# A change to a kernel

A Trainium2 kernel in raw Bass. Each change is traced through the code before it is run; then its result is given, and at the end why.

## The inputs

From the reference program:

~~~python
D_MODEL = 1024
BATCH = 1
SEQ = 256
DEPTH = 2
N_HEADS_A = 8
HEAD_DIM_A = 64
KV_LATENT = 256
IDX_HEADS = 8
IDX_DIM = 64
TOPK_MAX = 256
Q_BLOCK = 128
SSM_D_INNER = 1024
SSM_HEADS = 16
SSM_HEAD_DIM = SSM_D_INNER // SSM_HEADS
SSM_GROUPS = 2
SSM_STATE = 128
SSM_CONV = 4
SSM_CHUNK = 128
SC_WIDTH = D_MODEL
SC_CONV = 3
D_FF = -(-8 * D_MODEL // (3 * 256)) * 256
EPS = 1e-6
A_SIZES = (N_HEADS_A * HEAD_DIM_A, KV_LATENT, IDX_HEADS * IDX_DIM, IDX_DIM, IDX_HEADS)
B_SIZES = (SSM_D_INNER, SSM_D_INNER + 2 * SSM_GROUPS * SSM_STATE, SSM_HEADS)
D_IN_EVEN = sum(A_SIZES) + sum(B_SIZES)
D_OUT_EVEN = N_HEADS_A * HEAD_DIM_A + SSM_D_INNER
DEPTH_2 = 1
NORM_EPS = 1e-6
HG_HEADS = 4
HG_KDIM = 128
HG_VDIM = 128
HG_CHUNK = 64
HG_WIDTH = HG_HEADS * HG_KDIM
ATT_GROUPS = ((128, 1), (512, 4), (2048, 16))
ATT_N_GROUPS = 3
ATT_HEADS_PER_GROUP = 4
ATT_HEAD_DIM = 64
ATT_BLOCK = 128
ATT_WIDTH = ATT_N_GROUPS * ATT_HEADS_PER_GROUP * ATT_HEAD_DIM
PEER_HEADS = 8
def setup_inputs(seed=0):
    out = dict(first_inputs(seed))
    for name, value in second_inputs(seed + 1).items():
        if name != "x":
            out[name + "_2"] = value
    return out
def setup_inputs(seed=0):
    import zlib
    import numpy as np
    out = dict(_drawn_inputs(seed))
    spreads = {}
    factors = {'l0_kv_norm': 4.246,
     'l1_ffn_norm': 2.712,
     'norm1_g_2': 2.761,
     'hg_norm_g_2': 13.186,
     'hg_lb_logits_2': 43.493,
     'q_norm_g_2': 6.319,
     'k_norm_g_2': 25.147,
     'norm2_g_2': 24.288}
    for name, (base, spread) in spreads.items():
        noise = np.random.default_rng([zlib.crc32(name.encode()), seed]).standard_normal(out[name].shape)
        drawn = base * np.exp(spread * noise) if base else spread * noise
        out[name] = __import__('jax').numpy.asarray(drawn.astype(out[name].dtype))
    for name, factor in factors.items():
        out[name] = (out[name] * factor).astype(out[name].dtype)
    return out
~~~

## The kernel

This version passes the check below. Parts that the changes do not touch are left out, as marked.

~~~python
from contextlib import ExitStack
import concourse.bass as bass
import numpy as np
from concourse import mybir
ALU = mybir.AluOpType
ACT = mybir.ActivationFunctionType
AX = mybir.AxisListType
F32 = mybir.dt.float32
F32R = mybir.dt.float32r
U32 = mybir.dt.uint32
P = 128
S = 256
NT = S // P
D = 1024
# ... lines 15 to 18 left out
UNIT = 1024
SLOTS = 4
HALF = UNIT // 2
HSLOTS = 4
# ... lines 23 to 32 left out
PEER_H, PEER_K, NKEYS = 8, 16, 128
GATED = 48
EARLY = NKEYS - GATED
BUILD_ITERS = 4
BUILD_UNITS = GATED // BUILD_ITERS
PICKED = 32
T = S - PICKED
LANES = P // PICKED
FETCH = 3
# ... lines 42 to 173 left out
    used, full, at = [0] * 8, [0] * 8, {}
    for name, bank, iters in bank_turns():
        at[name] = (bank, used[bank], full[bank])
# ... lines 177 to 181 left out
def build(nc, stream, x, vec, row, row2, kv_w, br_w, key_w, u_rows, v_rows, gain_row, spill, out):
# ... lines 183 to 187 left out
    with ctx:
        ring = sb("ring", [P, SLOTS, UNIT])
        X = sb("X", [P, NT, D])
        XN = sb("XN", [P, NT, D])
        w_hi, w_lo = sb("w_hi", [P, HSLOTS, HALF], F32R), sb("w_lo", [P, HSLOTS, HALF], F32R)
# ... lines 193 to 215 left out
        stat = sb("stat", [P, 8])
        gstat = sb("gstat", [P, 16])
        att = sb("att", [P, 12])
        mx8 = sb("mx8", [P, 8])
# ... lines 220 to 281 left out
        keys = arena[:, ARENA - UNIT:ARENA]
        assert b.at <= ARENA - UNIT
# ... lines 284 to 295 left out
        CW = c.take(256)
# ... lines 297 to 300 left out
        SEL = c.take(NT * 3 * P, "p (n w c) -> p n w c", n=NT, w=3)
# ... lines 302 to 304 left out
        copies = arena[:, NKEYS * T:NKEYS * T + D]
        fetched = arena[:, NKEYS * T + D:NKEYS * T + (1 + FETCH) * D].rearrange("p (b f) -> p b f", b=FETCH)
        assert NKEYS * T + (1 + FETCH) * D <= ARENA
        expert_sum = copies
        pick_index = rows[:, 0:PICKED].bitcast(U32)
        pick_gate = rows[:, PICKED:2 * PICKED]
        pick_act = rows[:, 2 * PICKED:3 * PICKED]
        pick_weight = rows[:, 3 * PICKED:4 * PICKED]
        pick_rms = rows[:, 4 * PICKED:4 * PICKED + 1]
        last_tokens = slice(P - PICKED, P)
        index_f = CAND[:, 0:P]
        index_u = CW[:, 0:P].bitcast(U32)
# ... lines 317 to 326 left out
        loaded = [sem(f"unit_in_slot{s}") for s in range(SLOTS)]
        split = [sem(f"unit_of_slot{s}_split") for s in range(SLOTS)]
        rounded = sem("halves_rounded")
        first_split = sem("first_halves_split")
# ... lines 331 to 338 left out
        def ev(name):
            if name not in events:
                events[name] = sem(name)
            return events[name]
        def number(phase, e, i=0, k=1, more=0):
            p = PHASES[phase]
            return k * (p.first + e) + more if isinstance(i, int) and i == 0 else \
                i * (k * p.units) + (k * (p.first + e) + more)
        def slot(phase, e):
            return (PHASES[phase].first + e) % SLOTS
        def turn_of(phase, e, i=0, more=0):
            p = PHASES[phase]
            return (p.first + e) // SLOTS + more if isinstance(i, int) and i == 0 else \
                i * (p.units // SLOTS) + ((p.first + e) // SLOTS + more)
        def unit_in(phase, e, i=0):
            return loaded[slot(phase, e)], turn_of(phase, e, i, 1) * 16
        def half_rounded(phase, e, i, k):
            return rounded, number(phase, e, i, 2, k + 1)
        def half_split(phase, e, i, k):
            return (split[slot(phase, e)], turn_of(phase, e, i, 1)) if k else (first_split, number(phase, e, i, 1, 1))
        def unit_used(phase, e, i=0):
            return halves_used, number(phase, e, i, 2, 2)
        def half_slot(phase, e, k):
            return (2 * (PHASES[phase].first + e) + k) % HSLOTS
# ... lines 363 to 396 left out
        def over_chunks(eng, name, chunks, m, up, body, chain=None, per=0, second=None):
# ... lines 398 to 423 left out
        def of_heads(v, i):
            return v.rearrange("p (n f) -> p n f", f=head_group(i)[2])
        DIL_WIDTHS = [GROUPS * P * (i % NT + 1) for i in range(NT * 4)]
        block = ctx.enter_context(nc.Block())
        @block.sync
        def _(sp):
# ... lines 430 to 435 stand in the diff
                    .then_inc(ev(f"spilled{n % STAGED}"), 16)
            def back_one(n):
                sp.dma_start(back[:, n % BACK, :], spill[n]).then_inc(ev(f"back{n % BACK}_in"), 16)
            for p in PHASES.values():
                if p.iters == 1:
                    for e in range(p.units):
                        if p.first + e >= SLOTS:
                            sp.wait_ge(split[slot(p.name, e)], turn_of(p.name, e))
                        sp.dma_start(ring[:, slot(p.name, e), :], stream[p.first + e]) \
                            .then_inc(loaded[slot(p.name, e)], 16)
                    if p.name == "l0_index":
                        sp.dma_start(kvw, kv_w).then_inc(ev("kv_w_loaded"), 16)
                elif p.name == "peer_build":
                    for n in range(GATED):
                        i, e = n // BUILD_UNITS, n % BUILD_UNITS
                        sp.wait_ge(split[slot(p.name, e)], turn_of(p.name, e, i))
                        sp.dma_start(ring[:, slot(p.name, e), :], stream[p.first + n]) \
                            .then_inc(loaded[slot(p.name, e)], 16)
                        if n >= SPILL_LAG:
                            spill_one(n - SPILL_LAG)
                    for n in range(GATED - SPILL_LAG, GATED):
                        spill_late.append(n)
                elif p.name == "peer_rest":
                    for b in range(STAGED):
                        sp.wait_ge(ev(f"spilled{b}"), 16 * (GATED // STAGED))
                    sp.wait_ge(*full("G3", GROUPS_OF_4 // 4 - 1))
                    for n in range(GATED):
                        i, e = n // 4, n % 4
                        sp.wait_ge(split[slot(p.name, e)], turn_of(p.name, e, i))
                        sp.dma_start(ring[:, slot(p.name, e), :], stream[p.first + n]) \
                            .then_inc(loaded[slot(p.name, e)], 16)
# ... lines 467 to 469 left out
                        elif n > SLOTS and n - SLOTS + BACK - 1 < GATED:
                            sp.wait_ge(ev("reweighed"), n - SLOTS)
                            back_one(n - SLOTS + BACK - 1)
                elif p.name == "peer_late":
                    for n in range(EARLY):
                        i, e = n // 4, n % 4
                        sp.wait_ge(split[slot(p.name, e)], turn_of(p.name, e, i))
                        sp.dma_start(ring[:, slot(p.name, e), :], stream[p.first + n]) \
                            .then_inc(loaded[slot(p.name, e)], 16)
                        if spill_late:
                            spill_one(spill_late.pop(0))
                else:
                    with sp.Fori(0, p.iters) as i:
                        for e in range(p.units):
                            sp.wait_ge(split[slot(p.name, e)], turn_of(p.name, e, i))
# ... lines 485 to 490 stand in the diff
                sp.dma_start(out[t * P:(t + 1) * P, h * HALF:(h + 1) * HALF],
                             X[:, t, h * HALF:(h + 1) * HALF]).then_inc(stored, 16)
            sp.wait_ge(stored, 16 * 4)
        @block.gpsimd
        def _(pool):
            chain = Chain(pool, pool_chain)
# ... lines 497 to 499 left out
            pool.dma_start(rows[:], row.partition_broadcast(P)).then_inc(ev("rows_loaded"), 16)
# ... lines 501 to 506 left out
            chain(nc.gpsimd.memset(block64[64:128, 64:128], 1.0))
            chain(nc.gpsimd.memset(lower, 0.0))
            chain(nc.gpsimd.memset(lowerm, 0.0))
            chain(nc.gpsimd.affine_select(lower, lower, [[-1, 2 * P]], ALU.is_ge, -BIG, P, 1))
            chain(nc.gpsimd.affine_select(lowerm, lowerm, [[-1, 2 * P]], ALU.is_ge, -BIG, P, 1))
            chain(nc.gpsimd.tensor_scalar(lowerm, lowerm, -BIG, None, ALU.add))
# ... lines 513 to 520 stand in the diff
                                            w_hi[:, hs, :].bitcast(F32), ALU.subtract) \
                        .then_inc(split[slot(phase, e)] if k else first_split, 1)
            def fetch(s):
                if s == 0:
                    pool.wait_ge(ev("copies_made"), 1)
                    pool.wait_ge(ev("pick_index_in"), 16 * LANES)
                if s >= FETCH:
                    pool.wait_ge(ev("pick_used"), s - FETCH + 1)
                k = s % PICKED
                nc.gpsimd.indirect_dma_start(fetched[:, s % FETCH, :], None, (u_rows if s < PICKED else v_rows),
                                             bass.IndirectOffsetOnAxis(pick_index[:, k:k + 1], 0)) \
                    .then_inc(ev(f"fetched{s % FETCH}"), 16)
            def make_selector():
                pool.wait_ge(ev("copies_made"), 1)
                chain(nc.gpsimd.memset(selector[:], 0.0))
                into = selector[:, P - PICKED:P]
                for g in range(LANES):
                    chain(nc.gpsimd.tensor_tensor(into, into, ident[:, g * PICKED:(g + 1) * PICKED], ALU.add))
                pool.sem_inc(ev("selector_made"), 1)
            for p in PHASES.values():
                if p.name in ("peer_late", "peer_rest"):
                    continue
                if p.name == "peer_build":
                    begun = 0
                    for n in range(GATED):
                        split_unit(p.name, n % BUILD_UNITS, n // BUILD_UNITS)
# ... lines 547 to 555 left out
                    for s in range(begun, 2 * PICKED):
                        fetch(s)
                elif p.iters == 1:
                    for e in range(p.units):
                        split_unit(p.name, e)
                        if p.name == "l2_gates" and e == 12:
# ... lines 562 to 570 stand in the diff
                    pool.wait_ge(ev("x_final"), NT)
                    pool.dma_start(keys, key_w).then_inc(ev("keys_loaded"), 16)
        @block.tensor
        def _(pe):
            mm = nc.tensor.matmul
            def transposes(name, blocks):
# ... lines 577 to 580 left out
            def norm(n):
# ... lines 582 to 584 left out
                for j in range(4):
# ... lines 586 to 588 left out
                    transposes(f"hT{n}_{j}", [X[:, t, cc * P:(cc + 1) * P] for cc in (2 * j, 2 * j + 1)
# ... lines 590 to 598 left out
            def weights(phase, e, k, cols):
                hs = half_slot(phase, e, k)
                return w_hi[:, hs, cols], w_lo[:, hs, cols]
            def feature(dst, phase, e, i=0, after=None, between=None):
                for half in range(2):
                    pe.wait_ge(*half_split(phase, e, i, half))
                    for c in range(4):
# ... lines 606 to 610 left out
                        last = passes(dst, weights(phase, e, half, slice(c * P, (c + 1) * P)),
# ... lines 612 to 615 left out
            def feature_apart(dst, phase, e, i=0, after=None, n=S):
                for half in range(2):
                    pe.wait_ge(*half_split(phase, e, i, half))
                    for c in range(4):
# ... lines 620 to 622 left out
                        high, low = weights(phase, e, half, slice(c * P, (c + 1) * P))
# ... lines 624 to 627 left out
            def token(names, phase, e):
                for name in names:
                    pe.wait_ge(*before_turn(name))
                for u in range(2):
                    for half in range(2):
                        pe.wait_ge(*half_split(phase, e + u, 0, half))
                        for c in range(2):
                            k = 4 * u + 2 * half + c
                            for t in range(NT):
                                cols = slice(t * P, (t + 1) * P)
                                last = passes(bank(names[t])[:, 0:256],
                                              weights(phase, e + u, half, slice(c * 256, (c + 1) * 256)),
                                              (h_hi[:, k, cols], h_lo[:, k, cols]), k == 0, k == KC - 1, swap=True)
                        last.then_inc(halves_used, 1)
            def rows_product(n, phase, e, lhs, first, final, i=0, after=None, opens=False, between=None):
                for h in range(2):
# ... lines 644 to 651 left out
                    for t in range(NT):
                        cols = slice(t * P, (t + 1) * P)
                        last = passes(bank(f"{n}_{2 * t + h}")[:], weights(phase, e, h, slice(0, HALF)),
# ... lines 655 to 680 left out
            def mixer0():
# ... lines 682 to 693 left out
                def index_logits(j):
# ... lines 695 to 697 left out
                    for n, h in enumerate(heads):
                        half = slice(64 * (h % 2), 64 * (h % 2) + 64)
# ... lines 700 to 710 left out
                def values_of_latents(t):
                    pe.wait_ge(*before_turn(f"V{t}"))
                    for k in range(2):
                        last = mm(bank(f"V{t}")[:], CT[:, k, t * P:(t + 1) * P],
                                  kvw[:, UNIT + k * 512:UNIT + (k + 1) * 512], start=(k == 0), stop=(k == 1))
# ... lines 716 to 934 left out
            def mixer2():
# ... lines 936 to 960 left out
                def query_sums():
                    pe.wait_ge(ev("qk_sq"), 6)
                    pe.wait_ge(*before_turn("ssqq"))
                    halves = block64.rearrange("p (a b) -> p a b", b=64)[:, :, 0]
# ... lines 965 to 1103 left out
            def experts():
# ... lines 1105 to 1125 left out
                for phase, at in (("peer_early0", 0), ("peer_early1", PHASES["peer_early0"].iters)):
                    with pe.Fori(0, PHASES[phase].iters) as i:
                        for q in range(4):
                            pe.wait_ge(*before_turn(f"early{q}", i + at))
# ... lines 1130 to 1173 left out
                pe.wait_ge(ev("pick_used"), 2 * PICKED)
# ... lines 1175 to 1202 left out
        def _(act):
            A = nc.scalar.activation
            chain = Chain(act, scalar_chain)
            def round_unit(phase, e, i=0, halves=range(2)):
                act.wait_ge(*unit_in(phase, e, i))
                for k in halves:
                    if not isinstance(i, int) or 2 * (PHASES[phase].first + e) + k >= HSLOTS:
                        act.wait_ge(halves_used, number(phase, e, i, 2, k + 1 - HSLOTS))
# ... lines 1211 to 1216 left out
            def root(n):
                act.wait_ge(ev("mean_sq"), NTH[n] + 1)
                A(stat[:, 4:6], stat[:, 2:4], ACT.Sqrt).then_inc(ev("rms"), 1)
# ... lines 1220 to 1230 left out
            def norm_final():
                high(5, "final_norm")
                for t in range(NT):
                    A(XN[:, t, :], X[:, t, :], ACT.Square, accum_out=gstat[:, t:t + 1]).then_inc(ev("final_ssq"), 1)
                follow("l2_token", 0)
                for t in range(NT):
                    act.wait_ge(ev("x_final"), t + 1)
                    act.wait_ge(ev("final_ssq"), t + 1)
                    A(XN[:, t, :], X[:, t, :], ACT.Square, accum_out=gstat[:, 2 + t:3 + t]).then_inc(ev("final_ssq"), 1)
# ... lines 1240 to 1253 left out
            def square(t):
                A(XN[:, t, :], X[:, t, :], ACT.Square, accum_out=stat[:, t:t + 1]).then_inc(ev("ssq"), 1)
            def attention_step(name, i, lg, pt, widths):
                n = len(widths)
                if i < n:
                    act.wait_ge(ev(f"{name}_max"), i + 1)
                    A(lg[:, i % 2, 0:widths[i]], lg[:, i % 2, 0:widths[i]], ACT.Exp, bias=att[:, i % 4:i % 4 + 1],
                      accum_out=att[:, 4 + i % 4:5 + i % 4]).then_inc(ev(f"{name}_weights"), 1)
# ... lines 1262 to 1268 left out
            def mixer0():
# ... lines 1270 to 1292 left out
                for t in range(NT):
                    act.wait_ge(*unit_used("l0_index", 7))
                    A(XE[:, t * KV:(t + 1) * KV], bank(f"ckv{t}")[:, 0:KV], ACT.Square,
                      accum_out=gstat[:, t:t + 1]).then_inc(ev("latent_ssq"), 1)
# ... lines 1297 to 1386 left out
                def gate(n):
                    t, h = n // 2, n % 2
                    act.wait_ge(*unit_used("l0_z", KC - 1))
                    if h == 0:
                        A(Z[:, t, 0:512], bank(f"z_{n}")[:], ACT.Silu,
                          scale=stat[:, 6 + t:7 + t]).then_inc(*frees(f"z_{n}"))
                    else:
                        A(bank(f"z_{n}")[:], bank(f"z_{n}")[:], ACT.Silu,
                          scale=stat[:, 6 + t:7 + t]).then_inc(ev("z_gate"), 1)
                def group_sums(h):
                    for t in range(NT):
                        act.wait_ge(ev("y_gated"), 2 * h + t + 1)
                        A(XT[:, t, h * 512:(h + 1) * 512], XN[:, t, h * 512:(h + 1) * 512], ACT.Square,
                          accum_out=gstat[:, 2 * h + t:2 * h + t + 1]).then_inc(ev("y_ssq"), 1)
# ... lines 1401 to 1463 left out
            def mixer2():
# ... lines 1465 to 1467 left out
                for k in range(4):
                    act.wait_ge(*unit_used("l2_token", KC - 1))
                    A(VT[:, k // 2, (k % 2) * 512:(k % 2 + 1) * 512], bank(f"tok_{k}")[:],
                      ACT.Copy, scale=stat[:, 6 + k // 2:7 + k // 2]).then_inc(*frees(f"tok_{k}"))
# ... lines 1472 to 1474 left out
                for t in range(NT):
                    A(VT[:, t, 1024:1280], bank(f"tok{4 + t}")[:, 0:256], ACT.Copy,
                      scale=stat[:, 6 + t:7 + t]).then_inc(*frees(f"tok{4 + t}"))
# ... lines 1478 to 1523 left out
                def decay_exp(j):
                    half = slice(512 * (j % 2), 512 * (j % 2 + 1))
# ... lines 1526 to 1570 left out
            def experts():
# ... lines 1572 to 1582 left out
                for j in range(8):
                    if j < 4:
                        act.wait_ge(ev("h_scaled"), j + 1)
                        A(h_hi[:, 2 * j:2 * j + 2, :], bank(f"hT6_{j}")[:].rearrange("p (c t) -> p c t", t=S),
                          ACT.Copy).then_inc(ev("scaled_high"), 1)
                    act.wait_ge(*full(f"ps{j}"))
                    h0 = 4 * (j % 4 // 2)
                    A(PS[:, j // 4, h0:h0 + 4, j % 2, :], bank(f"ps{j}")[:].rearrange("p (h c) -> p h c", c=NKEYS),
                      ACT.Copy).then_inc(*frees(f"ps{j}"))
# ... lines 1592 to 1621 stand in the diff
                        if u == after:
                            act.wait_ge(ev("top_diff"), t + 1)
                            A(TS[:, t, :, :], TS[:, t, :, :], ACT.Exp,
                              scale=stat[:, 6 + t:7 + t]).then_inc(ev("top_exp"), 1)
                    if u == before_last:
                        for t in range(NT):
# ... lines 1628 to 1631 left out
                activated(EARLY - 1)
# ... lines 1633 to 1636 left out
                act.wait_ge(ev("pick_index_in"), 16 * LANES)
                act.wait_ge(ev("pick_gate_in"), 16 * LANES)
# ... lines 1639 to 1659 left out
                def late_step(n):
                    phase, at = ("peer_late", n) if n < EARLY else ("peer_rest", n - EARLY)
                    nxt = n + 1
                    act.wait_ge(*(unit_used(phase, at % 4 - 1, at // 4) if at else
                                  unit_used("peer_build", BUILD_UNITS - 1, BUILD_ITERS - 1) if n == 0 else
                                  unit_used("peer_late", 3, EARLY // 4 - 1)))
                    if nxt >= EARLY:
                        act.wait_ge(ev("reweighed"), nxt - EARLY + 1)
                    A(A_hi[:, nxt % 2, 0:T], chunk(GATED + nxt if nxt < EARLY else nxt - EARLY),
                      ACT.Copy).then_inc(ev("late_high"), 1)
                    follow(phase, at % 4, at // 4)
                for n in range(NKEYS - 1):
                    late_step(n)
                    if n == PICK_UNITS[PICKED - 21] + 1:
                        act.wait_ge(ev("pick_used"), PICKED)
# ... lines 1675 to 1677 left out
            chain(A(att[:, 0:1], ones[:, 0:1], ACT.Sqrt))
# ... lines 1679 to 1700 left out
        def _(dve):
            V = nc.vector
            chain = Chain(dve, vector_chain)
            def low_part(n, gain, nth):
                for j in range(4):
                    dve.wait_ge(ev("h_high"), 4 * (nth - 1) + j + 1)
                    for c in range(2):
                        ins = V.scalar_tensor_tensor(h_lo[:, 2 * j + c, :], bank(f"hT{n}_{j}")[:, c * S:(c + 1) * S],
                                                     vcol(gain, 2 * j + c), h_hi[:, 2 * j + c, :].bitcast(F32),
                                                     ALU.mult, ALU.subtract)
                    ins.then_inc(*((ev("query_low"), 1) if n == 6 else frees(f"hT{n}_{j}")))
            def norm_final(nth):
                low_part(5, "final_norm", nth)
                dve.wait_ge(ev("final_gain_loaded"), 16)
                for t in range(NT):
                    dve.wait_ge(ev("final_ssq"), NT)
                    V.tensor_tensor(X[:, t, :], X[:, t, :], final_gain, ALU.mult).then_inc(ev("x_final"), 1)
# ... lines 1718 to 1722 left out
                for t in range(NT):
                    V.tensor_scalar(X[:, t, :], X[:, t, :], gstat[:, 8 + t:9 + t], None, ALU.mult)
# ... lines 1725 to 1730 left out
                chain(V.tensor_tensor(stat[:, 6:8], gstat[:, 12:14], gstat[:, 8:10], ALU.mult))
                chain(V.tensor_tensor(stat[:, 4:6], stat[:, 6:8], stat[:, 6:8], ALU.mult))
                for t in range(NT):
                    ins = V.tensor_scalar(diag[:, t * P:(t + 1) * P], ident[:], stat[:, 6 + t:7 + t], None, ALU.mult)
                ins.then_inc(ev("diag"), 1)
            def norm_late(n, gain, nth):
                low_part(n, gain, nth)
                dve.wait_ge(ev("ssq"), NT * (NTH[n] + 1))
                V.tensor_scalar(stat[:, 2:4], stat[:, 0:2], 1.0 / D, EPS, ALU.mult, ALU.add).then_inc(ev("mean_sq"), 1)
                dve.wait_ge(ev("rms"), NTH[n] + 1)
                V.reciprocal(stat[:, 6:8], stat[:, 4:6]).then_inc(ev("inverse_rms"), 1)
# ... lines 1742 to 1747 left out
                V.memset(mx8[:], 0.0).then_inc(*frees(f"rb{n}"))
            def rescaled(n, gain):
                dve.wait_ge(ev("query_low"), 4)
                for j in range(4):
# ... lines 1752 to 1754 left out
                    ins.then_inc(ev("h_scaled"), 1)
                for j in range(4):
                    pair = slice(2 * j, 2 * j + 2)
                    dve.wait_ge(ev("scaled_high"), j + 1)
                    V.tensor_tensor(h_lo[:, pair, :], bank(f"hT{n}_{j}")[:].rearrange("p (c t) -> p c t", t=S),
                                    h_hi[:, pair, :].bitcast(F32), ALU.subtract).then_inc(*frees(f"hT{n}_{j}"))
            def add_to_residual(n, phase, e, i=0):
                for h in range(2):
                    dve.wait_ge(halves_used, number(phase, e, i, 2, h + 1))
                    for t in range(NT):
                        cols = slice(h * 512, (h + 1) * 512)
                        k = 2 * t + h
                        if n in SCALED_SUMS:
                            V.scalar_tensor_tensor(X[:, t, cols], bank(f"acc{n}_{k}")[:], stat[:, 6 + t:7 + t],
                                                   X[:, t, cols], ALU.mult, ALU.add).then_inc(*frees(f"acc{n}_{k}"))
                        else:
                            V.tensor_tensor(X[:, t, cols], X[:, t, cols], bank(f"acc{n}_{k}")[:],
# ... lines 1772 to 1794 left out
            def mixer0():
# ... lines 1796 to 1930 left out
                def gate(n):
# ... lines 1932 to 1936 left out
                    else:
                        dve.wait_ge(ev("z_gate"), t + 1)
                        V.tensor_tensor(y_of(n), y_of(n), bank(f"z_{n}")[:], ALU.mult).then_inc(ev("y_gated"), 1)
                        V.memset(mx8[:, 4 * t:4 * t + 4], 0.0).then_inc(*frees(f"z_{n}"))
# ... lines 1941 to 1951 left out
                def low_attended(j):
                    high, low = ((A_hi[:], A_lo[:]), (h_hi[:, 2:4, :], h_lo[:, 2:4, :]))[j]
                    dve.wait_ge(ev("oT_high"), j + 1)
                    V.tensor_tensor(low, bank(f"oT{j}")[:].rearrange("p (c t) -> p c t", t=S), high.bitcast(F32),
                                    ALU.subtract).then_inc(*frees(f"oT{j}"))
# ... lines 1957 to 2038 left out
            def split_product(q, event):
                chain(V.tensor_copy(A_hi[:, q % 2, :], PR[:, q % 2, :]))
                V.tensor_tensor(A_lo[:, q % 2, :], PR[:, q % 2, :], A_hi[:, q % 2, :].bitcast(F32),
                                ALU.subtract).then_inc(ev(event), 1)
            def ffn(n, name):
                def body(phase, e, q, turn, i, j):
# ... lines 2045 to 2055 left out
                    V.tensor_tensor(A_lo[:, q % 2, :], up[:, 0:S], A_hi[:, q % 2, :].bitcast(F32),
                                    ALU.subtract).then_inc(*frees(f"{name}_up{q % 2}"))
                over_chunks(dve, name, FC, 4, 2, body, chain, 4)
                add_to_residual(n, f"{name}_tail", PHASES[f"{name}_tail"].units - 1)
            def short_conv():
                def body(phase, e, q, turn, i, j):
# ... lines 2062 to 2075 left out
                    V.tensor_tensor(A_lo[:, q % 2, :], gate, A_hi[:, q % 2, :].bitcast(F32),
                                    ALU.subtract).then_inc(*frees(f"sc_gate{q}"))
                over_chunks(dve, "sc", KC, 2, 3, body, chain, 6)
                add_to_residual(2, "sc_tail", PHASES["sc_tail"].units - 1)
            def mixer2():
# ... lines 2081 to 2089 left out
                chain(V.tensor_tensor(lbt[:, 0:4], l0, lbt[:, 16:20], ALU.subtract))
                V.tensor_tensor(lbt[:, 4:8], l1, lbt[:, 16:20], ALU.subtract).then_inc(ev("lb_diff"), 1)
# ... lines 2092 to 2099 left out
                V.memset(mx8[:], 0.0).then_inc(*frees("rb5"))
# ... lines 2101 to 2119 left out
                for t in range(NT):
                    dve.wait_ge(*full(f"same{t}"))
                    w, at = (t + 1) * P, t * GROUPS * P
                    lo = slice(P, 2 * P) if t == 0 else slice(0, 2 * P)
# ... lines 2124 to 2132 left out
                V.tensor_tensor(ch(HG), ch(HS)[:, :, HG_C - 1:HG_C].broadcast_to([P, 16, HG_C]), ch(HS),
                                ALU.subtract).then_inc(ev("hg_sums"), 1)
# ... lines 2135 to 2156 left out
                for n in (1, 2):
                    dve.wait_ge(*read_out(f"kv{n - 1}"))
                    dve.wait_ge(*full(f"kv{n}"))
                    for h in range(HG_H):
                        cols = slice(h * P, (h + 1) * P)
# ... lines 2162 to 2166 left out
                for t in range(NT):
                    ins = V.tensor_scalar(qn[:, 12 * t:12 * t + 12], bank("ssqq")[:, 12 * t:12 * t + 12],
                                          stat[:, 4 + t:5 + t], None, ALU.mult)
# ... lines 2170 to 2174 left out
                for t in range(NT):
                    chain(V.tensor_scalar(qn[:, 12 * t:12 * t + 12], qn[:, 12 * t:12 * t + 12],
                                          stat[:, 6 + t:7 + t], None, ALU.mult))
# ... lines 2178 to 2193 left out
                for i in range(NT * 4 + 2):
# ... lines 2195 to 2208 left out
                    if i in (2, 3):
                        half = slice((i - 2) * 512, (i - 1) * 512)
# ... lines 2211 to 2217 left out
                for j in range(4):
                    c2 = slice(2 * j, 2 * j + 2)
# ... lines 2220 to 2226 left out
                    V.tensor_tensor(h_lo[:, c2, :], mg[:, c2, :], h_hi[:, c2, :].bitcast(F32),
                                    ALU.subtract).then_inc(ev("merged"), 1)
# ... lines 2229 to 2231 left out
            def experts():
                chain(V.tensor_copy(iota16, iota128[:, 0:16]))
                emitted = []
                def summed_early(n):
                    for u in range(len(emitted), min(len(emitted) + n, EARLY)):
                        phase, at = ("peer_early0", 0) if u < EARLY - 8 else ("peer_early1", EARLY - 8)
                        dve.wait_ge(*unit_used(phase, u % 4, (u - at) // 4))
# ... lines 2239 to 2244 stand in the diff
                        for k in range(2):
                            dve.wait_ge(*read_out(f"ps{4 * t + 2 * (h // 4) + k}"))
                            s, v = PS[:, t, h, k, :], T16[:, t, h, k, :]
                            at = ((t * PEER_H + h) * 2 + k) * 16
                            idx = I16[:, at:at + 16].bitcast(U32)
                            chain(V.max(v[:, 0:8], s))
# ... lines 2251 to 2265 left out
                    chain(V.tensor_copy(SEL[:, t, 2, 0:PEER_H], TS[:, t, :, 0]))
                    V.tensor_tensor(TS[:, t, :, :], TS[:, t, :, :],
                                    SEL[:, t, 2, 0:PEER_H].unsqueeze(2).broadcast_to([P, PEER_H, 16]),
                                    ALU.subtract).then_inc(ev("top_diff"), 1)
                    half = slice(t * 256, (t + 1) * 256)
# ... lines 2271 to 2283 left out
                    for k in range(2):
                        for n in range(4):
                            two = slice(2 * n, 2 * n + 2)
# ... lines 2287 to 2293 left out
                            chain(V.tensor_reduce(SEL[:, t, k, 32 * n:32 * n + 32], chosen, AX.X, ALU.add))
                            summed_early(1)
                for t in range(NT):
                    dve.wait_ge(ev("top_exp"), t + 1)
                    chain(V.tensor_reduce(PF[:, 0, 0:PEER_H], TS[:, t, :, :], AX.X, ALU.add))
                    chain(V.reciprocal(PF[:, 1, 0:PEER_H], PF[:, 0, 0:PEER_H]))
                    V.tensor_tensor(SEL[:, t, 2, :].rearrange("p (h c) -> p h c", h=PEER_H), TS[:, t, :, :],
                                    PF[:, 1, 0:PEER_H].unsqueeze(2).broadcast_to([P, PEER_H, 16]),
                                    ALU.mult).then_inc(ev("chosen"), 1)
                    dve.wait_ge(ev("chosen"), t + 1)
# ... lines 2304 to 2309 stand in the diff
                chain(V.tensor_copy(iota, iota128[:]))
                dve.wait_ge(ev("copies_in"), 16 * (1 + 2 * LANES))
                V.scalar_tensor_tensor(copies, copies, pick_rms, fetched[:, 0, :], ALU.mult,
                                       ALU.mult).then_inc(ev("copies_made"), 1)
                def pick(s):
                    b = fetched[:, s % FETCH, :]
                    k = s % PICKED
                    if s == 0:
                        dve.wait_ge(ev("copies_made"), 1)
                    if s == PICKED:
                        dve.wait_ge(ev("pick_gelu"), 1)
                        dve.wait_ge(ev("pick_gate_in"), 16 * LANES)
                        chain(V.tensor_tensor(pick_weight, pick_act, pick_gate, ALU.mult))
                    dve.wait_ge(ev(f"fetched{s % FETCH}"), 16 * (s // FETCH + 1))
                    if s < PICKED:
                        ins = V.scalar_tensor_tensor(b, b, 1.0, copies, ALU.mult, ALU.mult,
                                                     accum_out=pick_act[:, k:k + 1])
                    elif s == PICKED:
                        dve.wait_ge(ev("pick_used"), PICKED)
# ... lines 2329 to 2370 left out
                V.memset(mx8[:], 0.0).then_inc(*frees("iota"))
# ... lines 2372 to 2376 left out
                def split_unit(phase, e, i=0):
                    for k in range(2):
                        hs = half_slot(phase, e, k)
                        dve.wait_ge(*half_rounded(phase, e, i, k))
                        V.tensor_tensor(w_lo[:, hs, :], ring[:, slot(phase, e), k * HALF:(k + 1) * HALF],
                                        w_hi[:, hs, :].bitcast(F32), ALU.subtract) \
                            .then_inc(split[slot(phase, e)] if k else first_split, 1)
                def low(n):
                    dve.wait_ge(ev("late_high"), n + 1)
                    V.tensor_tensor(A_lo[:, n % 2, 0:T], chunk(GATED + n if n < EARLY else n - EARLY),
                                    A_hi[:, n % 2, 0:T].bitcast(F32), ALU.subtract).then_inc(ev("late_act"), 1)
# ... lines 2388 to 2394 left out
                split_unit("peer_late", 0)
                low(0)
                summed_build(GROUPS_OF_4 - 1)
                split_unit("peer_late", 1)
                for n in range(NKEYS):
                    if n + 1 < NKEYS:
                        low(n + 1)
                    if n in (EARLY - 4, EARLY - 3):
                        reweigh(n + 4 - EARLY)
                    if n >= EARLY and n - EARLY + 2 < GATED:
                        reweigh(n - EARLY + 2)
                    if n + 2 < NKEYS:
                        at = n + 2 - EARLY
                        if at < 0:
                            split_unit("peer_late", (n + 2) % 4, (n + 2) // 4)
                        else:
                            split_unit("peer_rest", at % 4, at // 4)
# ... lines 2412 to 2422 left out
                for k in (0, 2, 1, 3):
                    t, cols = k // 2, slice(k % 2 * HALF, (k % 2 + 1) * HALF)
                    dve.wait_ge(*full(f"picked_rows{k}"))
                    V.tensor_tensor(X[:, t, cols], X[:, t, cols], bank(f"picked_rows{k}")[:],
# ... lines 2427 to 2443 left out
def _features(w):
    n = w.shape[1] // P
    return w.reshape(KC, P, n, P).transpose(2, 1, 0, 3).reshape(n, P, UNIT)
def _tokens(w):
    n = w.shape[1] // 256
    return w.reshape(2, 4, P, n, 256).transpose(3, 0, 2, 1, 4).reshape(2 * n, P, UNIT)
def _rows(w):
    return w.reshape(-1, P, UNIT)
# ... lines 2452 to 2515 left out
~~~

## The check

Each version is built for the chip and then run in the instruction-level simulator with its race detector on. The run must end, and the outputs must be finite and agree with the reference within bounds. A version can fail by a data race, a semaphore race, a deadlock, NaN or inf, wrong values, a read of memory that it has not written, or a refusal by the build. The simulator fills memory that was never written with NaN and refuses most reads of bytes that still belong to an earlier tile.

## Change 1, to the kernel above

~~~diff
--- before.py
+++ after.py
@@ -430,6 +430,19 @@
             for t in range(NT):
                 sp.dma_start(X[:, t, :], x[t * P:(t + 1) * P, :]).then_inc(ev("x_loaded"), 16)
             spill_late = []
+            def copy_last_tokens():
+                sp.wait_ge(ev("h_scaled"), 4)
+                sp.dma_start(fetched[:, 0, :], gain_row.partition_broadcast(P)).then_inc(ev("copies_in"), 16)
+                for g in range(LANES):
+                    lanes = slice(g * PICKED, (g + 1) * PICKED)
+                    sp.dma_start(copies[lanes, :], X[last_tokens, 1, :]).then_inc(ev("copies_in"), 16)
+                    sp.dma_start(pick_rms[lanes, :], stat[last_tokens, 7:8]).then_inc(ev("copies_in"), 16)
+            def spread_picks():
+                sp.wait_ge(ev("pick_index"), 1)
+                for g in range(LANES):
+                    lanes = slice(g * PICKED, (g + 1) * PICKED)
+                    sp.dma_start(pick_index[lanes, :], index_u[last_tokens, lanes]).then_inc(ev("pick_index_in"), 16)
+                    sp.dma_start(pick_gate[lanes, :], SEL[last_tokens, 1, 2, lanes]).then_inc(ev("pick_gate_in"), 16)
             def spill_one(n):
                 sp.wait_ge(*read_out(f"build{n % 3}", n // 3))
                 sp.dma_start(spill[n], stage[:, n % STAGED, :]) \
@@ -485,6 +498,10 @@
                             sp.dma_start(ring[:, slot(p.name, e), :],
                                          stream[bass.ds(i * p.units + (p.first + e), 1), :, :]
                                          .rearrange("u p f -> p (u f)")).then_inc(loaded[slot(p.name, e)], 16)
+                    if p.name == "peer_early0":
+                        copy_last_tokens()
+                    if p.name == "peer_early1":
+                        spread_picks()
             for k in (0, 2, 1, 3):
                 t, h = k // 2, k % 2
                 sp.wait_ge(*read_out(f"picked_rows{k}"))
@@ -513,8 +530,8 @@
             chain(nc.gpsimd.affine_select(band, lower, [[1, 2 * P]], ALU.is_ge, -BIG, 0, -1))
             nc.gpsimd.iota(iota128[:], [[1, P]], 0, 0,
                            allow_small_or_imprecise_dtypes=True).then_inc(ev("consts_made"), 1)
-            def split_unit(phase, e, i=0):
-                for k in range(2):
+            def split_unit(phase, e, i=0, halves=range(2)):
+                for k in halves:
                     hs = half_slot(phase, e, k)
                     pool.wait_ge(*half_rounded(phase, e, i, k))
                     nc.gpsimd.tensor_tensor(w_lo[:, hs, :], ring[:, slot(phase, e), k * HALF:(k + 1) * HALF],
@@ -562,9 +579,10 @@
                             pool.wait_ge(ev("ya_ready"), 1)
                             pool.dma_start(branch_w, br_w).then_inc(ev("branch_loaded"), 16)
                 else:
+                    early = p.name in ("peer_early0", "peer_early1")
                     with pool.Fori(0, p.iters) as i:
                         for e in range(p.units):
-                            split_unit(p.name, e, i)
+                            split_unit(p.name, e, i, range(1 if early and e == 3 else 2))
                 if p.name == "l0_feature":
                     pool.dma_start(final_gain, row2.partition_broadcast(P)).then_inc(ev("final_gain_loaded"), 16)
                 if p.name == "l2_token":
@@ -1592,30 +1610,12 @@
                 def activated(u):
                     act.wait_ge(ev("early_sum"), u + 1)
                     A(chunk(GATED + u), bank(f"early{u % 4}")[:, 0:T], ACT.Gelu).then_inc(*frees(f"early{u % 4}"))
-                def copy_last_tokens():
-                    act.dma_start(fetched[:, 0, :], gain_row.partition_broadcast(P)).then_inc(ev("copies_in"), 16)
-                    for g in range(LANES):
-                        lanes = slice(g * PICKED, (g + 1) * PICKED)
-                        act.dma_start(copies[lanes, :], X[last_tokens, 1, :]).then_inc(ev("copies_in"), 16)
-                        act.dma_start(pick_rms[lanes, :], stat[last_tokens, 7:8]).then_inc(ev("copies_in"), 16)
-                def spread_picks():
-                    act.wait_ge(ev("pick_index"), 1)
-                    for g in range(LANES):
-                        lanes = slice(g * PICKED, (g + 1) * PICKED)
-                        act.dma_start(pick_index[lanes, :], index_u[last_tokens, lanes]) \
-                            .then_inc(ev("pick_index_in"), 16)
-                        act.dma_start(pick_gate[lanes, :], SEL[last_tokens, 1, 2, lanes]) \
-                            .then_inc(ev("pick_gate_in"), 16)
                 before_last = 4 * PHASES["peer_early0"].iters
                 for u in range(EARLY):
                     phase, at = ("peer_early0", u) if u < before_last else ("peer_early1", u - before_last)
                     follow(phase, at % 4, at // 4)
                     act.wait_ge(*unit_used(phase, at % 4, at // 4))
                     A(chunk(GATED + u), bank(f"early{u % 4}")[:, T:2 * T], ACT.Copy).then_inc(ev("early_low"), 1)
-                    if u == 8:
-                        copy_last_tokens()
-                    if u == before_last + 1:
-                        spread_picks()
                     if u >= 1:
                         activated(u - 1)
                     for t, after in enumerate((32, 58)):
@@ -2239,6 +2239,14 @@
                         dve.wait_ge(ev("early_low"), u + 1)
                         hidden = bank(f"early{u % 4}")[:, 0:T]
                         V.tensor_tensor(hidden, hidden, chunk(GATED + u), ALU.add).then_inc(ev("early_sum"), 1)
+                        if u % 4 == 1:
+                            phase, at = ("peer_early0", 0) if u + 2 < EARLY - 8 else ("peer_early1", EARLY - 8)
+                            i = (u + 2 - at) // 4
+                            hs = half_slot(phase, 3, 1)
+                            dve.wait_ge(*half_rounded(phase, 3, i, 1))
+                            V.tensor_tensor(w_lo[:, hs, :], ring[:, slot(phase, 3), HALF:UNIT],
+                                            w_hi[:, hs, :].bitcast(F32), ALU.subtract) \
+                                .then_inc(split[slot(phase, 3)], 1)
                         emitted.append(u)
                 for t in range(NT):
                     for h in range(PEER_H):
@@ -2304,6 +2312,8 @@
                 chain(V.scalar_tensor_tensor(index_f, SEL[:, 1, 0, :], float(NKEYS), SEL[:, 1, 1, :], ALU.mult, ALU.add))
                 V.tensor_copy(index_u, index_f).then_inc(ev("pick_index"), 1)
                 summed_early(EARLY - 8 - len(emitted))
+                chain(V.scalar_tensor_tensor(mx8[:], SEL[:, 0, 0, 0:8], 1.0, SEL[:, 0, 1, 0:8], ALU.mult, ALU.mult,
+                                             accum_out=att[:, 0:1]))
                 for t in range(NT):
                     dve.wait_ge(*read_out(f"sel{t}"))
                 iota = bank("iota")[:, 0:P]
~~~

### Trace

1. Hunks in order.
 - SP: `copy_last_tokens` and `spread_picks` become SP functions. They touch `fetched[:, 0]`, `copies`, `pick_rms`, `pick_index` and `pick_gate`, and the semaphores `h_scaled`, `pick_index`, `copies_in`, `pick_index_in`, `pick_gate_in`.
 - SP calls: the first after the `peer_early0` loop, the second after the `peer_early1` loop.
 - Pool: `split_unit` gains `halves`; the early phases skip half 1 of e = 3.
 - ACT: both functions and their calls at u = 8 and u = 73 go.
 - DVE: `summed_early` splits half 1 of unit u+2 when u % 4 == 1, touching `w_lo`, `w_hi`, `ring`, `rounded` and `split`.
 - DVE: one new product writes `mx8` and `att[:, 0:1]`.

2. Coverage of the moved half. EARLY = 128 - 48 = 80; `peer_early0` holds 72 units and `peer_early1` holds 8. DVE acts at u = 1, 5, ..., 69, 73, 77. u = 1 gives unit 3, phase early0, i = 0. u = 33 gives unit 35, i = 8. u = 69 gives unit 71, since 71 < 72, i = 17. u = 73 gives unit 75, early1, i = 0. u = 77 gives unit 79, i = 1. These are exactly the e = 3 units, 20 in all, each once. Pool still increments `first_split` for their half 0, so its count is whole.

3. Can `split[slot]` now be met by the wrong engine's increment? Before the first DVE increment, DVE waits `half_rounded(phase, 3, i, 1)`. ACT rounds only after `unit_in`, and SP loaded that unit only after `split[slot]` had reached the earlier turn. The next Pool increment on the slot, in `peer_build`, passes through the same load and rounding. Increments on a slot are therefore serial. Closed.

4. Buffers of that split. For unit 3 half 1, half slot (2·(first+3)+1) % 4 was last used by unit 1 half 1. ACT waits `halves_used` at number + k + 1 - HSLOTS before rounding, so PE has finished the old `w_hi` and `w_lo`, and DVE inherits that through `rounded`. PE waits `half_split(..., 1)` before reading, and SP waits `split` before reloading the ring slot. The operands are the ones DVE later uses in its own `split_unit`: two SBUF inputs over all 128 partitions, starting in the same quadrant. Legal and ordered.

5. Does PE, ACT and DVE waiting form a cycle in the early phases? At u = 1 DVE has already incremented `early_sum` to 2. Rounding unit 3 half 1 needs PE to have used unit 1, which DVE has already waited for. ACT step 1 needs only `early_sum` 1 in `activated(0)`, and step 2 begins with `follow`. The body of `follow` is left out, but each of PE's two units of half slots bounds how far ahead it can go, and step 2 itself needs only sums already issued. At the middle trip u = 29 DVE needs unit 31 rounded, before ACT's step 32.

6. ACT blocks at u = 32 and 58 on `top_diff`. At step 32 it first needs unit 32 used, hence unit 31 split, hence DVE sum 29; it also calls `activated(31)`, which needs sum 31. The new need is weaker. Could DVE demand rounding that lies behind the block? Before `top_diff` 1, sum 33 was already impossible, as it needs `early_low` 34; thus no split later than that of 29 is there. For `top_diff` 2, sum 57 wants unit 59, and ACT's step 58 calls `follow` before that wait. No cycle on the printed lines.

7. `copy_last_tokens` on SP. The last early0 load, unit 71, needs unit 67's split, which DVE does after sum 65. DVE calls `summed_early(EARLY - 8 - len(emitted))`, reaching sum 71, before it waits `copies_in` for 16·(1 + 2·4) = 144. SP issues 1 + 8 DMAs, total 144. `h_scaled` reaches 4 long before. It can be satisfied.

8. Is the region free? `copies` and `fetched` may share bytes with `keys` at the arena's end. SP's preceding `split` waits run back through Pool or DVE, `rounded` on ACT and `halves_used` on PE; PE has finished the score products, because ACT took every `full("ps{j}")` before its early loop. The issue point is later than u = 8, so old readers are ordered too. `stat[:, 7:8]` and X are read after `h_scaled`, which follows the norm on DVE; the X residual sums that write X again come after the picks. Plain 4-byte copies from SP are HWDGE, as they were from ACT; the Trainium skill's DMA page says the SP and ACT queues share the same 16 engines, and only the full count shows that data landed. The waits take full sums.

9. `spread_picks` on SP: is there a deadlock? SP must first load unit 79, so it needs unit 75's split, which DVE does after sum 73. DVE's sums 72 to 79 are in left-out lines, as is the place of `pick(0)`. Could `pick(0)` precede sum 73? `pick(0)` waits `fetched0`; Pool fetches only in `peer_build`, after `split_unit` of build unit 0, number 80 in early terms. Rounding 80 half 0 waits for PE's use of unit 78. PE opens unit 78 with `before_turn("early2")`, and the previous use, unit 74, is freed by `activated(74)`, needing DVE sum 74. So a version that passes must already issue sum 74 before `pick(0)` can return; sum 73 is earlier. The suspected cycle closes.

10. Data of `spread_picks`. `wait_ge(ev("pick_index"), 1)` follows the `index_u` copy; DVE waited `chosen` before it, so `SEL[:, 1, 2]` is written. Pool and ACT still wait `16 * LANES` = 64 on `pick_index_in`, and ACT and DVE on `pick_gate_in`, four DMAs each. The removed ACT block had no other waiter: ACT waits `pick_index_in` only after `activated(EARLY - 1)`, while SP needs no ACT step beyond the rounding of 75, the copy of step 73 and their predecessors, so this also ends.

11. DVE's wait `read_out("sel{t}")` follows sum 71, whose last split covers unit 71. PE can finish early0, and ACT step 72 can pass `activated(71)`. Good.

12. The added product reads `SEL[:, 0, 0:2, 0:8]`, written by chained reductions, all in SBUF and fp32. `mx8` is scratch: on the printed lines DVE otherwise only zeroes it to attach increments. The new write is chained, ahead of the `iota` memset. `att[:, 0:1]` was last seen in attention, long before. ACT work after step 72 needs `early_sum` 73, incremented after the chained product; work up to `early_low` 72 is ordered before it. An ACT use of `att` inside the rest of step 71 or in step 72 would be unordered, and lines 1628 to 1631 are left out; nothing printed there names it.

13. Weighing. No certain fault was found. The riskiest access is the e = 3 half split on DVE together with SP's late spread of picks; `before_turn(f"early{q}", i + at)` with Pool's split before fetching closes the cycle, and `half_rounded` orders the buffers. What remains is unseen `att` use and the unseen DVE order. The forecast is a pass.

Verdict before the run: it passes the check (chance of passing: 80 in 100).

### Result

The version failed with a data race.

~~~text
RaceCondition: Single-core race (core 0)
WRITE(ring) without proper synchronization with prior op READ(ring) which is Pool instruction #580, but this WRITE is only synchronized with Pool instructions through #579. The current op is SDMA packets on HWDGE queue of SP (qSPDynamicHW) engines 0,1,2,3,4,5,6,7,8,9,10,11,12,13,14,15 (#284 on engine 0).
Prior Instruction I-2197 :  PL TensorTensor wait:S[halves_rounded]>=R[Pool_tmp_2194] out=[dt.float32r@w_lo_set+1024:[[2048, 128], [1, 512]]] in=[dt.float32@ring_set+1024:[[4096, 128], [1, 512]], dt.float32@w_hi_set+1024:[[2048, 128], [1, 512]]] op=AluOpType.subtract  update:S[first_halves_split]++1
Current Instruction I-691 :  SP DMACopy out=[dt.float32@ring_set+1024:[[4096, 128], [1, 1024]], R64[SP_bcreg0_lo:SP_bcreg0_hi]] in=[dt.float32@stream_set:R[SP_tmp_689][[1024, 128], [1, 1024]], R64[SP_bcreg0_lo:SP_bcreg0_hi]] queue=qSPDynamicHW mode=Copy oob_is_err=True cce_op=AluOpType.bypass single_packet=False ant_dge_precooked=True  update:S[unit_in_slot1]+=16
~~~

## Trying a fix

The prior operation is Pool's `tensor_tensor`, I-2197, reading `ring_set+1024`, slot 1's first half, and incrementing `halves_rounded`'s successor `first_halves_split`. The current one is SP's I-691, reloading all of slot 1 through `unit_in_slot1`. SP waits only `split[slot(p.name, e)]`. Before the change Pool split half 0, then half 1, so the half 1 increment of `split` covered both reads. Now `range(1 if early and e == 3 else 2)` leaves Pool half 0, and the new DVE block increments `split[slot(phase, 3)]` after waiting only `half_rounded(phase, 3, i, 1)`. That wait orders ACT's roundings, not Pool's read: SP knows Pool through #579, one short of #580. A repair can put Pool's half 0 before DVE's increment. Waiting there on `half_split(phase, 3, i, 0)` covers all 20 units and every reload, those of `peer_build` included, at one place.

~~~diff
--- before.py
+++ after.py
@@ -2244,4 +2244,5 @@
                             i = (u + 2 - at) // 4
                             hs = half_slot(phase, 3, 1)
+                            dve.wait_ge(*half_split(phase, 3, i, 0))
                             dve.wait_ge(*half_rounded(phase, 3, i, 1))
                             V.tensor_tensor(w_lo[:, hs, :], ring[:, slot(phase, 3), HALF:UNIT],
~~~

Pool increments `first_split` once per unit, including e = 3, so `number(phase, 3, i, 1, 1)` is exact, and SP inherits Pool's read through DVE's increment. Pool's half 0 needs only an earlier rounding than the half 1 DVE already awaits, so no new cycle appears; later increments follow in Pool's order. The remaining risk is a second fault hidden so far: the left-out DVE order around `spread_picks`, or an unseen use of `att`. Chance of passing: 84 in 100.

The patched version passed the check.

The pass confirms that waiting for Pool's half 0 before DVE's increment removes the race; the patched version was not run on a chip. The patch cures the fault, though it holds back DVE's subtraction too, where only its increment has to follow Pool's read; a wait at SP's reload would also do. Not all later increments are in "Pool's order": in `peer_late` and `peer_rest`, DVE's `split_unit` increments `first_split`.

## Why change 1 failed

The deciding rule, from the Trainium skill, is that engines synchronize only through semaphores. Before the change both reads stood on Pool's one queue, and the increment that SP waits for came with the second, so it stood for both. A chip could be harmed: a late Pool could read the next unit's weights (not run).

The trace in hindsight. Step 4 went wrong. It says "SP waits `split` before reloading the ring slot" and assumed that this covered every reader of the slot, though it examined only DVE's half. Step 2 had noted that Pool still increments `first_split` for half 0, yet did not ask whether SP waits for that semaphore.

Step 3 tested only whether increments of `split` could be confused. That they are serial does not show what each increment stands for.

The printed code answers it: DVE's chain for unit 3 half 1 goes back to ACT's rounding and, through `halves_used`, to PE's use of unit 1. Neither includes Pool's split of unit 3 half 0.

Step 13 then named `half_rounded` as what "orders the buffers"; it orders ACT's rounding, and PE's earlier use of the half slot, before DVE's split, but not Pool's read before SP's reload. The patched version adds the missing link.

Step 12 has a smaller slip, which did not decide the run. It says that ACT work after step 72 needs `early_sum` 73, but on the printed lines step 73 makes its copy before `activated(72)` waits for that count.

To carry over. When one of two reads of a buffer moves to another engine along with the increment that frees the buffer, check that the refilling DMA still waits for the read left behind, since that increment no longer follows it on one queue.
